# A change to a kernel

A Trainium2 kernel in raw Bass. Each change is traced through the code before it is run; then its result is given, and at the end why.

## The inputs

From the reference program:

~~~python
D_MODEL = 2048
BATCH = 1
SEQ = 256
DEPTH = 1
DEC_BATCH = 8
DEC_SEQ = 16
PAST_LEN = 256
CHUNK = 64
N_META = 16
H_ATT = 4
DQK_ATT = 128
DV_ATT = 256
H_M = 4
DQK_M = 128
DV_M = 256
D_FF = 4 * D_MODEL
N_BUCKETS = 32
MAX_DISTANCE = 128
Q_BLOCK = 128
M_BLOCK = 64
EPS = 1e-6
NEG = -1e30
ATT_QK = H_ATT * 2 * DQK_ATT
ATT_V = H_ATT * DV_ATT
M_QK = H_M * DQK_M
M_V = H_M * DV_M
N_IN = 2 * ATT_QK + ATT_V + 2 * M_QK + M_V + 2 * H_M + M_V
kernel_name = 'hymba_diffattn_mlstm_stream_step'
_drawn_inputs = setup_inputs
def setup_inputs(seed: int = 0) -> dict:
    key = jax.random.key(seed)
    ks = jax.random.split(key, 32)
    f32 = jnp.float32
    def nrm(k, shape, s):
        return s * jax.random.normal(k, shape, f32)
    return {
        'x_prompt': nrm(ks[0], (BATCH, SEQ, D_MODEL), 1.0),
        'x_sample': nrm(ks[1], (DEC_BATCH, DEC_SEQ, D_MODEL), 1.0),
        'cache_k': nrm(ks[2], (DEPTH, DEC_BATCH, PAST_LEN, H_ATT, 2 * DQK_ATT), 1.0),
        'cache_v': nrm(ks[3], (DEPTH, DEC_BATCH, PAST_LEN, H_ATT, DV_ATT), 1.0),
        'state_C': nrm(ks[4], (DEPTH, DEC_BATCH, H_M, DV_M, DQK_M), 1.0),
        'state_n': nrm(ks[5], (DEPTH, DEC_BATCH, H_M, DQK_M), 1.0),
        'state_m': nrm(ks[6], (DEPTH, DEC_BATCH, H_M), 1.0),
        'meta_tokens': nrm(ks[7], (N_META, D_MODEL), 1.0),
        'rel_bias': nrm(ks[8], (N_BUCKETS, H_ATT), 0.5),
        'norm1_g': 1.0 + nrm(ks[9], (DEPTH, D_MODEL), 0.02),
        'w_in': nrm(ks[10], (DEPTH, D_MODEL, N_IN), D_MODEL ** -0.5),
        'b_i': nrm(ks[11], (DEPTH, H_M), 0.1),
        'b_f': 3.0 + nrm(ks[12], (DEPTH, H_M), 0.1),
        'q_norm_g': 1.0 + nrm(ks[13], (DEPTH, DQK_ATT), 0.02),
        'k_norm_g': 1.0 + nrm(ks[14], (DEPTH, DQK_ATT), 0.02),
        'lambda_q1': nrm(ks[15], (DEPTH, DQK_ATT), 0.1),
        'lambda_k1': nrm(ks[16], (DEPTH, DQK_ATT), 0.1),
        'lambda_q2': nrm(ks[17], (DEPTH, DQK_ATT), 0.1),
        'lambda_k2': nrm(ks[18], (DEPTH, DQK_ATT), 0.1),
        'subln_g': 1.0 + nrm(ks[19], (DEPTH, DV_ATT), 0.02),
        'mnorm_g': 1.0 + nrm(ks[20], (DEPTH, M_V), 0.02),
        'w_out': nrm(ks[21], (DEPTH, D_MODEL, D_MODEL), D_MODEL ** -0.5),
        'norm2_g': 1.0 + nrm(ks[22], (DEPTH, D_MODEL), 0.02),
        'w_up': nrm(ks[23], (DEPTH, D_MODEL, D_FF), D_MODEL ** -0.5),
        'w_down': nrm(ks[24], (DEPTH, D_FF, D_MODEL), D_FF ** -0.5),
    }
def setup_inputs(seed=0):
    import zlib
    import numpy as np
    out = dict(_drawn_inputs(seed))
    spreads = {}
    factors = {'q_norm_g': 4.987, 'k_norm_g': 2.852, 'subln_g': 5.732, 'mnorm_g': 8.0, 'norm2_g': 3.436}
    for name, (base, spread) in spreads.items():
        noise = np.random.default_rng([zlib.crc32(name.encode()), seed]).standard_normal(out[name].shape)
        drawn = base * np.exp(spread * noise) if base else spread * noise
        out[name] = __import__('jax').numpy.asarray(drawn.astype(out[name].dtype))
    for name, factor in factors.items():
        out[name] = (out[name] * factor).astype(out[name].dtype)
    return out
~~~

## The kernel

This version passes the check below. Parts that the changes do not touch are left out, as marked.

~~~python
import math
from contextlib import ExitStack
import concourse.bass as bass
from concourse import mybir
P = 128
D = 2048
KT = D // P
SEQ, BD, TD, PAST, META = 256, 8, 16, 256, 16
CHUNK = 64
NH, DQ, DV = 4, 128, 256
DFF = 4 * D
NS = BD * TD
NPR = META + SEQ
TOK = NS + NPR
ROWS = (NS, P, P, NPR - 2 * P)
STARTS = (NPR, 0, P, 2 * P)
SAMPLE = slice(NPR, TOK)
LIVE = slice(META, TOK)
TAIL = ROWS[3]
KEYS = PAST + TD
ATTW = NH * 2 * DQ
N_MQ = 2 * ATTW + NH * DV
N_GATE = N_MQ + 2 * NH * DQ + NH * DV
# ... lines 24 to 31 left out
QKEYS = (P + META, NPR)
# ... lines 33 to 49 left out
X_HALF = (P - META) // 2
# ... lines 51 to 59 left out
STEPS = [x for n in range(BD) for x in (n, ("p", n // 2, n % 2))]
# ... lines 61 to 73 left out
HEAD_AT = (("rows", 0), ("decay", 0), ("scores", 1), ("expo", 1), ("ksw", 1), ("states", 2), ("weigh", 3), ("cn", 4),
           ("take0", 4), ("take1", 5), ("take2", 5), ("take3", 6), ("num", 6), ("hsum", 6), ("cp", 7), ("og", 7),
           ("hroot", 8), ("hturn", 11), ("gate", 11))
EXPO_LATE, EXPO_TAIL = 3 * P, 5 * P
DVX = DV + 2
# ... lines 79 to 91 left out
    last = 4 * (T_HEADS - T_M) - 1
# ... lines 93 to 101 left out
    last = 4 * (T_OUT - T_HEADS - 1)
# ... lines 103 to 112 left out
Y_STARTS = (NPR, META, META + P)
Y_OUT = 2 * len(Y_PLAN)
Y_OUT_SUMMED = 2 * 2 * 4
LAST_IN_BANK = [("nout")] + [(x, *y, NH - 1) for x, y in (("num", (0,)), ("num", (1,)), ("num", (2,)), ("cp", ()),
# ... lines 117 to 128 left out
def plan_banks():
# ... lines 130 to 166 left out
    for _, what, h in HEAD_PLAN:
# ... lines 168 to 177 left out
        elif what == "num":
            for x in range(3):
                u.add(("num", x, h), (4, 0, 1)[x])
# ... lines 181 to 191 left out
def build(nc, x_prompt, x_sample, cache_k, cache_v, state_C, state_n, state_m, meta_tokens, rel_bias, norm1_g,
# ... lines 193 to 198 left out
    with ctx:
# ... lines 200 to 217 left out
        with ExitStack() as s:
            gz = sb("gz", [P, 4 * NH * DV], scope=s)
        with ExitStack() as s:
            av_rows = sb("av_rows", [P, 4, NH * DV], scope=s)
        C_rows = sb("C_rows", [P, BD, 2, P])
        C_T = sb("C_T", [P, BD, DVX])
# ... lines 224 to 229 left out
        o_rows = sb("o_rows", [P, 2, DV])
# ... lines 231 to 241 left out
        m0 = sb("m0", [NH, BD])
        m_out = sb("m_out", [NH, BD + 1])
        cols = sb("cols", [P, 2, 4, NH])
# ... lines 245 to 264 left out
        with ExitStack() as s:
            kc = sb("kc", [P, 2, ATTW], scope=s)
            vc = sb("vc", [P, 2, 2, NH * DV], scope=s)
# ... lines 268 to 277 left out
        with ExitStack() as s:
# ... lines 279 to 282 left out
            k_rows = sb("k_rows", [P, 4, P], scope=s)
            v_rows = sb("v_rows", [P, 4, DVX], scope=s)
            h_rows = sb("h_rows", [P, 3, DV], scope=s)
            k_sw = sb("k_sw", [P, BD, P], scope=s)
            expo = sb("expo", [P, 6 * P], scope=s)
            q_iw = sb("q_iw", [P, BD // 2, 2, 2 * TD], scope=s)
            swm = sb("swm", [P, NH, BD], scope=s)
            k_swp = sb("k_swp", [P, 3, P], scope=s)
            C_pout = sb("C_pout", [P, 2, P], scope=s)
            n_in = sb("n_in", [BD * NH, P], scope=s)
            nT = sb("nT", [P, BD, NH], scope=s)
# ... lines 294 to 296 left out
            bmask = sb("bmask", [P, BD], scope=s)
# ... lines 298 to 309 left out
        def S(name):
            if name not in names:
                names[name] = sem(name)
            return names[name]
# ... lines 314 to 318 left out
        def filled(ins, key):
            ins.then_inc(full[uses[key][0]], 1)
# ... lines 321 to 350 left out
        def split_hi(e, pair, j, after=None):
# ... lines 352 to 362 left out
        def split_lo(e, pair, j, after=None):
# ... lines 364 to 370 left out
        def mm_tile(e, pair, j, hi, lo, before=None, after=None, at=slice(0, TOK), used=None, each=None):
# ... lines 372 to 394 left out
        def mm_out(e, t, after=None):
# ... lines 396 to 442 left out
        def mm_down(e, g, c2, half, tail=False):
# ... lines 444 to 456 left out
            for kq in range(4):
                pair, j = g * KT + 4 * c2 + (T_MLP // 2 + KT // 2 + 2 * half + kq // 2), kq % 2
                for qs in ((0,), (1,), (2, 3)) if tail and kq == 3 else ((0,), (1,), (2,), (3,)):
# ... lines 460 to 470 left out
        def _(e):
# ... lines 472 to 479 left out
            dma(xn[0:META, 1, later], meta_tokens[:, later], "x_small")
            e.wait_ge(S("tail_zero"), 2)
            dma(xn[0:TAIL, 3, later], x_prompt[0, 2 * P - META:SEQ, later], "x_small")
# ... lines 483 to 511 left out
            for h in range(NH):
# ... lines 513 to 515 left out
                for i in range(2):
                    dma(bias_p[:, h, i * QKEYS[0]:i * QKEYS[0] + QKEYS[i]],
                        bass.AP(tensor=bias_rows.tensor, offset=at - META - P * i,
# ... lines 519 to 526 left out
            with nc.allow_non_contiguous_dma("small"):
                dma(m_sample[0].rearrange("b h -> h b"), m_out[:, 0:BD], "m_stored")
                dma(m_prompt[0].rearrange("o h -> h o"), m_out[:, BD:BD + 1], "m_stored")
# ... lines 530 to 533 left out
            dma(vp[2 * P:NPR], av_rows[0:TAIL, 3], "v_stored")
            for b in range(1, BD):
# ... lines 536 to 578 left out
            dma(n_sample[0].rearrange("b h d -> (b h) d"), n_out[0:BD * NH], "n_stored")
            dma(n_prompt[0, 0], n_out[BD * NH:], "n_stored")
# ... lines 581 to 600 left out
        def _(e):
            xs, xp = x_sample.rearrange("b t d -> (b t) d"), x_prompt[0]
            for c in range(4):
                cs, there = slice(4 * c * P, 4 * (c + 1) * P), S(f"x_in{c}")
                if c == 0:
                    e.dma_start(xn[0:META, 1, cs], meta_tokens[:, cs]).then_inc(there, 16)
                e.dma_start(xn[:, 0, cs], xs[:, cs]).then_inc(there, 16)
                if c == 0:
                    e.dma_start(xn[META:META + X_HALF, 1, cs], xp[0:X_HALF, cs]).then_inc(there, 16)
# ... lines 610 to 651 left out
        def _(e):
            e.preload_act_table_set("natural_log_exp_and_others")
            e.dma_start(g1_rows[:], norm1_g[0].rearrange("(k p) -> k p", p=P)).then_inc(S("g1_in"), 16)
            for c in range(4):
                cs = slice(4 * c * P, 4 * (c + 1) * P)
                e.dma_start(xn[:, 2, cs], x_prompt[0, P - META:2 * P - META, cs]).then_inc(S(f"x_in{c}"), 16)
                at = 0 if c else X_HALF
                e.dma_start(xn[META + at:P, 1, cs], x_prompt[0, at:P - META, cs]).then_inc(S(f"x_in{c}"), 16)
                if c == 0:
                    e.wait_ge(S("tail_zero"), 1)
                    e.dma_start(xn[0:TAIL, 3, cs], x_prompt[0, 2 * P - META:SEQ, cs]).then_inc(S("x_in0"), 16)
# ... lines 663 to 670 left out
            def square_rows(r):
                e.activation(gz[0:ROWS[r], 0:D], xn[0:ROWS[r], r], ACT.Square,
                             accum_out=st4[0:ROWS[r], 0, r:r + 1]).then_inc(S("x_squared"), 1)
# ... lines 674 to 706 left out
            def qk_norm(t, q):
                u = t - T_AV
                cols = pair_cols(u)
                if q == 0:
                    if u:
                        done(e, ("n", u - 1, 1))
                    e.activation(n_sq[:, :, cols], zt[:, 2 * u:2 * u + 2, cols], ACT.Square).then_inc(S("n_squared"), 1)
                elif q == 2:
                    read_out(e, ("n", u, 0), ("n", u, 1))
                    e.activation(n_root[:, :, cols], n_mean[:, :, cols], ACT.Ln).then_inc(S("n_logged"), 1)
# ... lines 717 to 719 left out
                    e.activation(n_y[:, :, cols], n_root[:, :, cols], ACT.Exp, scale=-0.5).then_inc(S("n_rooted"), 1)
                    e.wait_ge(S("n_rooted"), u + 1)
                    e.activation(n_root[:, :, cols], n_y[:, :, cols], ACT.Square).then_inc(S("n_y2"), 1)
            for t in range(T_AV, T_M):
                split_hi(e, (t + 1) // 2, (t + 1) % 2, after=lambda q: qk_norm(t, q))
            def att_work():
                for slot, what, n in ATT_PLAN:
                    yield slot
                    step = STEPS[n] if what in ("exp", "turn", *OUT_STEPS) else None
                    if what == "ko":
# ... lines 730 to 735 left out
                        taken(e.activation(ko[0:TAIL, 3], b[0:TAIL, 3 * P:4 * P], ACT.Copy), ("ko", n))
# ... lines 737 to 742 left out
                        e.dma_start(kp[2 * P:NPR, cs], ko[0:TAIL, 3]).then_inc(S("ko_out"), 16)
                    elif what == "keys":
                        i = 2 * n[1]
                        k = take(e, ("kT", n[0], i))
                        if n[0]:
                            done(e, ("s", n[0] - 1, 1))
                        taken(e.activation(kT[:, 2 * i:2 * i + 2].rearrange("p c k -> p (c k)"), k[:], ACT.Copy),
                              ("kT", n[0], i))
                    elif what == "exp":
                        nk = keys_of(step)
                        e.wait_ge(S("neg_max"), n + 1)
                        for c in range(2):
                            last = e.activation(s_sb[:, c, 0:nk], s_sb[:, c, 0:nk], ACT.Exp, bias=smx[:, 1, c:c + 1],
                                                accum_out=smx[:, 2, c:c + 1])
                        last.then_inc(S("p_made"), 1)
                    elif what == "turn":
                        w = take(e, ("w", step))
                        if n >= 2:
                            done(e, ("o", STEPS[n - 2]))
                        parts = w_parts(step)
                        wide = [x for x in parts if x[1] == P]
                        ins = e.activation(wT[:, n % 2, 0:len(wide)].rearrange("p a q -> p (a q)"),
                                           w[:, 0:len(wide) * P], ACT.Copy)
                        if len(wide) < len(parts):
                            x = len(wide)
                            ins = e.activation(wT[0:TAIL, n % 2, x], w[0:TAIL, x * P:(x + 1) * P], ACT.Copy)
                        taken(ins, ("w", step))
                    elif what == "osum":
                        o = take(e, ("o", step))
                        if n >= 2:
                            done(e, ("oT", STEPS[n - 2]))
                        e.activation(o_rows[:, n % 2], o[:, 0:DV], ACT.Square,
                                     accum_out=ocol[:, n % 2, 0:1]).then_inc(S("o_squared"), 1)
                    elif what == "oroot":
                        c = ocol[:, n % 2]
                        e.wait_ge(S("o_meaned"), n + 1)
                        e.activation(c[:, 2:3], c[:, 1:2], ACT.Ln).then_inc(S("o_logged"), 1)
                        e.wait_ge(S("o_logged"), n + 1)
                        e.activation(c[:, 3:4], c[:, 2:3], ACT.Exp, scale=-0.5).then_inc(S("o_rooted"), 1)
                        e.wait_ge(S("o_scaled"), n + 1)
                        o = take(e, ("o", step))
                        taken(e.activation(o_rows[:, n % 2], o[:, 0:DV], ACT.Copy, scale=c[:, 5:6]), ("o", step))
                    elif what == "oturn":
                        b = take(e, ("oT", step))
                        for half in range(2):
                            bh = b[:, half * P:(half + 1) * P]
                            if is_stream(step):
                                at = NPR + step * TD
                                ins = e.activation(zt[:, half:8:2, at:at + TD],
                                                   bh.rearrange("p (h q) -> p h q", q=32)[:, :, 0:TD], ACT.Copy,
                                                   scale=g_sub[:, half:half + 1])
                            else:
                                _, h, i = step
                                at = META + i * P
                                ins = e.activation(zt[:, 2 * h + half, at:at + P], bh, ACT.Copy,
                                                   scale=g_sub[:, half:half + 1])
                        taken(ins, ("oT", step))
            side = Side(att_work())
            for t in range(T_M, T_HEADS):
                split_hi(e, (t + 1) // 2, (t + 1) % 2, after=lambda q: side())
            side.finish()
            def head_work():
                for slot, what, h in HEAD_PLAN:
                    yield slot
                    vo = None if what == "take" else mvo[:, h % 2]
                    if what == "rows":
                        for half in range(2):
                            b = take(e, (f"vn{half}", h))
                            if h:
                                done(e, ("cp", h - 1))
                            e.activation(v_rows[:, 0:3, half * P:half * P + P],
                                         b[:, 0:3 * P].rearrange("p (r n) -> p r n", n=P), ACT.Copy)
                            ins = e.activation(v_rows[0:TAIL, 3, half * P:half * P + P], b[0:TAIL, 3 * P:4 * P],
                                               ACT.Copy)
                            taken(ins, (f"vn{half}", h))
                    elif what == "expo":
                        e.wait_ge(S("expo_pre"), h + 1)
                        for lo, hi_, r, n in ((0, P, 0, P), (P, EXPO_LATE, 1, P),
                                              (EXPO_LATE + P - META, EXPO_TAIL, 2, P),
                                              (EXPO_TAIL + P - TAIL, EXPO_TAIL + P, 3, TAIL)):
                            last = e.activation(expo[0:n, lo:hi_], expo[0:n, lo:hi_], ACT.Exp,
                                                bias=cols[0:n, 0, r, h:h + 1])
                        last.then_inc(S("expo_exp"), 1)
                    elif what == "states":
                        for i in range(4):
                            b = take(e, ("ct", h, i))
                            ins = e.activation(C_T[:, 2 * i:2 * i + 2, 0:DV], b[:].rearrange("p (s d) -> p s d", d=DV),
                                               ACT.Copy)
                            taken(ins, ("ct", h, i))
                    elif what == "hsum":
                        if h:
                            done(e, ("hT", 1, h - 1))
                            e.wait_ge(S("h_scaled"), h)
                        e.wait_ge(S("h_step"), 9 * h + 2)
                        for x in range(3):
                            b = take(e, ("num", x, h))
                            last = e.activation(h_rows[:, x], b[:, 0:DV], ACT.Square, accum_out=hc[:, 0, x:x + 1])
                        last.then_inc(S("h_squared"), 1)
                    elif what == "og":
                        if h:
                            e.wait_ge(S("og_log"), h)
                        e.wait_ge(S(f"mo_in{h % 2}"), 16 * (h // 2 + 1))
                        e.activation(og_abs[:], vo[:, 2:4], ACT.Abs).then_inc(S("og_step"), 1)
                        e.wait_ge(S("og_step"), 3 * h + 1)
                        e.activation(og_abs[:], og_abs[:], ACT.Exp, scale=-1.0).then_inc(S("og_step"), 1)
                        e.wait_ge(S("og_step"), 3 * h + 2)
                        e.activation(og_abs[:], og_abs[:], ACT.Ln, bias=1.0).then_inc(S("og_step"), 1)
                    elif what == "hroot":
                        e.wait_ge(S("h_meaned"), h + 1)
                        e.activation(hc[:, 5], hc[:, 4], ACT.Ln).then_inc(S("h_logged"), 1)
                        e.wait_ge(S("h_logged"), h + 1)
                        e.activation(hc[:, 6], hc[:, 5], ACT.Exp, scale=-0.5).then_inc(S("h_rooted"), 1)
                        e.wait_ge(S("og_log"), h + 1)
                        e.activation(vo[:, 2:4], vo[:, 2:4], ACT.Exp).then_inc(S("og_made"), 1)
                        e.wait_ge(S("h_scaled"), h + 1)
                        for x in range(3):
                            b = take(e, ("num", x, h))
                            taken(e.activation(h_rows[:, x], b[:, 0:DV], ACT.Copy, scale=hc[:, 8, x:x + 1]),
                                  ("num", x, h))
                    elif what == "mix":
                        read_out(e, ("hT", 0, h), ("hT", 1, h))
                        e.wait_ge(w_used, 4 * (T_OUT - 1) + 3 + h // 2)
                        for x in range(2):
                            e.activation(a_hi[:, 8 + 2 * h + x, LIVE], m1[:, h + 4 * x, LIVE],
                                         ACT.Copy).then_inc(S("mix_hi_made"), 1)
                    elif what == "att_mix":
                        e.wait_ge(w_used, 4 * (T_OUT - 1) + h + 1)
                        read_out(e, *[("oT", a) for a in STEPS])
                        for k in range(4 * h, 4 * h + 4):
                            e.activation(a_hi[:, k, LIVE], zt[:, k, LIVE], ACT.Copy).then_inc(S("mix_hi_made"), 1)
# ... lines 873 to 929 left out
        def _(e):
# ... lines 931 to 934 left out
            e.memset(zt[:, 0:8, 0:META], 0.0).then_inc(S("z_set"), 1)
# ... lines 936 to 984 left out
            spans = [(NPR + n * TD, TD) for n in range(BD)] + [(0, NPR)]
            per = lambda x: x[0:NH, SAMPLE].rearrange("h (b t) -> h b t", t=TD)
            def gate(n):
# ... lines 988 to 1007 left out
                elif n == 8:
                    for s_, (at, w) in enumerate(spans):
                        last = e.tensor_tensor_scan(mrow[0:NH, at:at + w], lf[0:NH, at:at + w], ipre[0:NH, at:at + w],
                                                    m0[:, s_:s_ + 1] if s_ < BD else 0.0, ALU.add, ALU.max)
# ... lines 1012 to 1015 left out
                elif n == 11:
                    step(tt(per(swrow), per(arow), per(crow)[:, :, TD - 1:TD].to_broadcast([NH, BD, TD]), ALU.add))
                    step(ts(swrow[0:NH, 0:NPR], arow[0:NH, 0:NPR], crow[0:NH, NPR - 1:NPR], None, ALU.add))
                elif n == 12:
                    tt(iwrow[0:NH, 0:NS].rearrange("h (b t) -> h b t", t=TD), per(crow),
                       m0[:].rearrange("h (b o) -> h b o", o=1).to_broadcast([NH, BD, TD]),
                       ALU.add).then_inc(S("rows_ready"), 1)
                    e.tensor_copy(m_out[:, 0:BD], per(mrow)[:, :, TD - 1]).then_inc(S("m_out_made"), 1)
                    e.tensor_copy(m_out[:, BD:BD + 1], mrow[0:NH, NPR - 1:NPR]).then_inc(S("m_out_made"), 1)
                elif n == 17:
                    b = take(e, "gcols")
                    cols16 = cols[:].rearrange("p a r h -> p (a r) h")
# ... lines 1028 to 1031 left out
                    e.tensor_copy(cols16[0:TAIL, 3], psum16[0:TAIL, 3])
                    taken(e.tensor_copy(cols16[0:TAIL, 7], psum16[0:TAIL, 7]), "gcols")
# ... lines 1034 to 1063 left out
            def qk_norm(t, q):
                u = t - T_AV
                cols = pair_cols(u)
                if q == 0 and u >= 2:
                    take_av(u - 2)
                elif q == 1:
                    for x in range(2):
                        b = take(e, ("n", u, x))
                        ins = ts(n_mean[:, x, cols], b[:, cols], 1.0 / DQ, EPS, ALU.mult, ALU.add)
                        taken(ins, ("n", u, x))
                elif q == 3:
                    e.wait_ge(S("n_y2"), u + 1)
                    stt(n_root[:, :, cols], n_root[:, :, cols], -0.5, n_mean[:, :, cols], ALU.mult,
                        ALU.mult).then_inc(S("n_nwt"), 1)
                    e.wait_ge(S("n_nwt"), 2 * u + 1)
                    stt(n_y[:, :, cols], n_root[:, :, cols], 1.5, n_y[:, :, cols], ALU.add, ALU.mult).then_inc(S("n_nwt"), 1)
                    e.wait_ge(S("n_nwt"), 2 * u + 2)
                    pair = zt[:, 2 * u:2 * u + 2, cols]
                    stt(pair, pair, (g_q if u < 4 else g_k)[:, 0:1], n_y[:, :, cols], ALU.mult,
                        ALU.mult).then_inc(S("n_done"), 1)
            def take_av(n):
# ... lines 1085 to 1087 left out
                taken(e.tensor_copy(av_rows[0:TAIL, 3, cs], b[0:TAIL, 3 * P:4 * P]), ("av", n))
# ... lines 1089 to 1133 left out
            def att_work():
                for slot, what, n in ATT_PLAN:
# ... lines 1136 to 1161 left out
                    elif what == "osum":
                        c = ocol[:, n % 2]
                        e.wait_ge(S("o_squared"), n + 1)
                        ts(c[:, 1:2], c[:, 0:1], 1.0 / DV, EPS, ALU.mult, ALU.add).then_inc(S("o_meaned"), 1)
# ... lines 1166 to 1208 left out
            def decay(h):
                if h:
                    done(e, ("num", 2, h - 1))
                c = cB[:, h]
                e.tensor_copy(C_T[:, :, DV:DVX], nT[:, :, h:h + 1].to_broadcast([P, BD, DVX - DV]))
                tt(expo[:, 0:P], c[:, SAMPLE], gmask[:, 1], ALU.add)
                tt(expo[:, P:2 * P - META], c[:, META:P], gmask[:, 0, META:P], ALU.add)
                e.tensor_copy(expo[:, 2 * P - META:EXPO_LATE], c[:, P:NPR])
                late = EXPO_LATE + P - META
                tt(expo[:, late:late + P], c[:, P:2 * P], gmask[:, 0], ALU.add)
                e.tensor_copy(expo[:, late + P:EXPO_TAIL], c[:, 2 * P:NPR])
                tt(expo[0:TAIL, EXPO_TAIL + P - TAIL:], c[0:TAIL, 2 * P:NPR], gmask[0:TAIL, 0, 0:TAIL],
# ... lines 1221 to 1225 left out
            def weigh(h):
                sx = take(e, ("sx", h))
                e.wait_ge(S("expo_exp"), h + 1)
                tt(expo[:, 0:128], expo[:, 0:128], sx[:, 0:128], ALU.mult)
                late, tail = expo[:, EXPO_LATE + P - META:EXPO_TAIL], expo[0:TAIL, EXPO_TAIL + P - TAIL:]
                tt(late, late, sx[:, 128:272], ALU.mult)
                taken(tt(tail, tail, sx[0:TAIL, 272:288], ALU.mult), ("sx", h))
                sy = take(e, ("sy", h))
                taken(tt(expo[:, P:EXPO_LATE], expo[:, P:EXPO_LATE], sy[:, META:NPR], ALU.mult), ("sy", h))
            def state_keys(h):
                read_out(e, ("kn", h))
                if h:
                    done(e, ("cp", h - 1))
                tt(k_sw[:], k_rows[:, 0:1].to_broadcast([P, BD, P]),
                   swm[:, h].rearrange("p (s o) -> p s o", o=1).to_broadcast([P, BD, P]), ALU.mult)
                for r in range(2):
                    ts(k_swp[:, r], k_rows[:, r + 1], cols[:, 1, r + 1, h:h + 1], None, ALU.mult)
                ts(k_swp[0:TAIL, 2], k_rows[0:TAIL, 3], cols[0:TAIL, 1, 3, h:h + 1], None,
                   ALU.mult).then_inc(S("k_sw_made"), 1)
            one_h = S("h_step")
            def h_step(ins, h, n):
                ins.then_inc(one_h, 1)
                e.wait_ge(one_h, 9 * h + n)
            def h_mean(h):
                if h:
                    read_out(e, *[("num", x, h - 1) for x in range(3)])
                for x in range(3):
                    b = take(e, ("num", x, h))
                    ins = ts(hc[:, 1, x:x + 1], b[:, DV:DV + 1], -1.0, emcol[:, x, h:h + 1], ALU.mult, ALU.max)
                h_step(ins, h, 1)
                for x in range(3):
                    d = hc[:, 1, x:x + 1]
                    ins = tt(d, bank[uses["num", x, h][0]][:, DV:DV + 1], d, ALU.max)
                h_step(ins, h, 2)
                h_step(e.reciprocal(hc[:, 2], hc[:, 1]), h, 3)
                h_step(tt(hc[:, 3], hc[:, 2], hc[:, 2], ALU.mult), h, 4)
                e.wait_ge(S("h_squared"), h + 1)
                h_step(tt(hc[:, 3], hc[:, 3], hc[:, 0], ALU.mult), h, 5)
                ts(hc[:, 4], hc[:, 3], 1.0 / DV, EPS, ALU.mult, ALU.add).then_inc(S("h_meaned"), 1)
            def h_newton(h):
                e.wait_ge(S("h_rooted"), h + 1)
                h_step(tt(hc[:, 7], hc[:, 6], hc[:, 6], ALU.mult), h, 6)
                h_step(tt(hc[:, 7], hc[:, 7], hc[:, 4], ALU.mult), h, 7)
                h_step(ts(hc[:, 7], hc[:, 7], -0.5, 1.5, ALU.mult, ALU.add), h, 8)
                h_step(tt(hc[:, 7], hc[:, 7], hc[:, 6], ALU.mult), h, 9)
                tt(hc[:, 8], hc[:, 7], hc[:, 2], ALU.mult).then_inc(S("h_scaled"), 1)
            def new_state(h, i):
                b = take(e, ("cn", h, i))
                for half in range(2):
                    for x in range(2):
                        s_, at = 2 * i + x, (2 * half + x) * P
                        ins = stt(C_rows[:, s_, half], C_rows[:, s_, half],
                                  iwB[:, h, TD * s_ + TD - 1:TD * s_ + TD], b[:, at:at + P], ALU.mult, ALU.add)
                taken(ins, ("cn", h, i))
            def new_rest(h):
                b = take(e, ("cp", h))
                if h:
                    e.wait_ge(S("Cp_stored"), 16 * h)
                e.tensor_copy(C_pout[:].rearrange("p a d -> p (a d)"), b[:, 0:DV]).then_inc(S("Cp_made"), 1)
                tt(n_new[:, 0:BD, h], nT[:, :, h], iwB[:, h, TD - 1::TD], ALU.mult).then_inc(S("n_decayed"), 1)
                e.wait_ge(S("n_decayed"), h + 1)
                tt(n_new[:, 0:BD, h], n_new[:, 0:BD, h], b[:, DV:DV + BD], ALU.add)
                taken(e.tensor_copy(n_new[:, BD, h:h + 1], b[:, DV + BD:DV + BD + 1]), ("cp", h))
            def enter():
# ... lines 1290 to 1299 stand in the diff
                e.wait_ge(S("swm_made"), 1)
                read_out(e, "nT")
            def head_work():
                for slot, what, h in HEAD_PLAN:
                    yield slot
                    vo = None if what == "take" else mvo[:, h % 2]
                    if what == "enter":
                        enter()
                    elif what == "att_mix":
                        for k in range(4 * h, 4 * h + 4):
                            e.wait_ge(S("mix_hi_made"), k + 1)
                            tt(a_lo[:, k, LIVE], zt[:, k, LIVE], a_hi[:, k, LIVE].bitcast(F32),
                               ALU.subtract).then_inc(S("mix_lo_made"), 1)
                    elif what == "rows":
                        b = take(e, ("kn", h))
                        if h:
                            done(e, ("cp", h - 1))
                        e.tensor_copy(k_rows[:, 0:3], b[:, 0:3 * P].rearrange("p (r n) -> p r n", n=P))
                        taken(e.tensor_copy(k_rows[0:TAIL, 3], b[0:TAIL, 3 * P:4 * P]), ("kn", h))
                    elif what == "decay":
                        decay(h)
                    elif what == "weigh":
                        weigh(h)
                    elif what == "hsum":
                        h_mean(h)
                    elif what == "hroot":
                        h_newton(h)
                    elif what == "ksw":
                        state_keys(h)
                    elif what == "take":
                        new_state(*h)
                    elif what == "cp":
                        new_rest(h)
                    elif what == "og":
                        e.wait_ge(S("og_step"), 3 * h + 3)
                        stt(vo[:, 2:4], vo[:, 2:4], 0.0, og_abs[:], ALU.min, ALU.subtract).then_inc(S("og_log"), 1)
                    elif what == "gate":
                        e.wait_ge(S("og_made"), h + 1)
                        for x in range(2):
                            b = take(e, ("hT", x, h))
                            ins = stt(m1[:, h + 4 * x, LIVE], b[:, LIVE], g_m[:, 2 * h + x:2 * h + x + 1],
                                      vo[:, 2 + x, LIVE], ALU.mult, ALU.mult)
                            taken(ins, ("hT", x, h))
                    elif what == "mix":
                        read_out(e, ("hT", 0, h), ("hT", 1, h))
                        for x in range(2):
                            k = 8 + 2 * h + x
                            e.wait_ge(S("mix_hi_made"), k + 1)
                            tt(a_lo[:, k, LIVE], m1[:, h + 4 * x, LIVE], a_hi[:, k, LIVE].bitcast(F32),
                               ALU.subtract).then_inc(S("mix_lo_made"), 1)
                    elif what == "nout":
                        b = take(e, "nout")
                        taken(e.tensor_copy(n_out[:], b[0:9 * NH, 0:P]), "nout")
            stream(T_HEADS, T_OUT2, Side(head_work()))
            e.wait_ge(S("Cp_stored"), 16 * NH)
            e.wait_ge(S("n_stored"), 32)
            def new_x(t, q):
                for k in x2_due(t, q):
                    e.wait_ge(S("x2_hi_made"), k + 1)
                    stt(x2g_lo[:, k, LIVE], x2_bank(k)[:, LIVE], g2[:, k:k + 1], x2g_hi[:, k, LIVE].bitcast(F32),
                        ALU.mult, ALU.subtract).then_inc(S("x2_lo_made"), 1)
# ... lines 1361 to 1431 left out
        def _(e):
            def mm(out, lhsT, rhs, start, stop):
                return e.matmul(out, lhsT, rhs, start=start, stop=stop, skip_group_check=True)
            def turn(key, blocks):
# ... lines 1436 to 1439 left out
                filled(last, key)
            def row_blocks(tile):
                return [(r * P, tile[:, STARTS[r]:STARTS[r] + ROWS[r]]) for r in range(4)]
            e.wait_ge(S("consts"), 3)
            def turn_x(ks):
                for k in ks:
# ... lines 1446 to 1449 left out
                    filled(last, ("xT", k))
# ... lines 1451 to 1466 left out
            for r in range(4):
                last = mm(b[:, STARTS[r]:STARTS[r] + ROWS[r]], ones[:], diag[:, r, 0:ROWS[r]], True, True)
            filled(last, "rstd")
            e.wait_ge(S("gw_lo_made"), 1)
            b = fill(e, "gates")
            for k in range(KT):
                mm(b[:, 0:TOK], gw_hi[:, 8 * k:8 * k + P], a_hi[:, k], k == 0, False)
                mm(b[:, 0:TOK], gw_hi[:, 8 * k:8 * k + P], a_lo[:, k], False, False)
                last = mm(b[:, 0:TOK], gw_lo[:, 8 * k:8 * k + P], a_hi[:, k], False, k == KT - 1)
            filled(last, "gates")
            def gate_work():
                for slot, what, n in GATE_PLAN:
                    yield slot
                    if what == "lam":
                        e.wait_ge(S("lam_prod"), 1)
                        b = fill(e, "lam")
                        filled(mm(b[:, 0:2], ones[:], lamp[:], True, True), "lam")
                    elif what == "rb":
                        e.wait_ge(S("rb_b_made"), 1)
                        for h in range(NH):
                            rows = slice(BUCKETS * h, BUCKETS * (h + 1))
                            b = fill(e, ("rb", h, n))
                            filled(mm(b[:, 0:NPR], rb_b[rows], oh[rows, NPR * n:NPR * (n + 1)], True, True), ("rb", h, n))
                    elif n == 17:
                        e.wait_ge(S("rows_exp"), 3)
                        b = fill(e, "gcols")
                        for x, at in enumerate((NPR, META, META + P)):
                            e.transpose(b[0:P, 32 + NH * x:32 + NH * (x + 1)], emrow[0:NH, at:at + P], ident[0:NH, 0:NH])
                        for a, row in enumerate((arow, swrow)):
                            for r in range(4):
                                last = e.transpose(b[0:ROWS[r], 4 * (4 * a + r):4 * (4 * a + r) + NH],
                                                   row[0:NH, STARTS[r]:STARTS[r] + ROWS[r]], ident[0:NH, 0:NH])
                        filled(last, "gcols")
# ... lines 1500 to 1506 left out
            def qk_sums(t, q):
# ... lines 1508 to 1510 left out
                elif q == 1:
                    e.wait_ge(S("n_squared"), u + 1)
                    for x in range(2):
                        b = fill(e, ("n", u, x))
                        filled(mm(b[:, pair_cols(u)], ones[:], n_sq[:, x, pair_cols(u)], True, True), ("n", u, x))
# ... lines 1516 to 1518 left out
            def turn_rows(key, tile):
# ... lines 1520 to 1522 left out
                filled(last, key)
            for t in range(T_AV, T_M):
                mm_tile(e, t // 2, t % 2, a_hi, a_lo, after=lambda q: qk_sums(t, q))
            def scores(n, b):
                if is_stream(b):
                    read_out(e, *[("kT", b, i) for i in range(4)])
                for c in range(2):
                    s_ = fill(e, ("s", b, c))
                    if is_stream(b):
                        q0 = NPR + b * TD
                        for h in range(NH):
# ... lines 1534 to 1536 left out
                            mm(out[:, 0:PAST], q, kT[:, hc], True, True)
                            last = mm(out[:, PAST:KEYS], q, zt[:, 8 + hc, q0:q0 + TD], True, True)
                    else:
                        _, h, i = b
                        hc, q0 = 2 * h + c, META + i * P
                        last = mm(s_[:, 0:QKEYS[i]], zt[:, hc, q0:q0 + P], zt[:, 8 + hc, 0:QKEYS[i]], True, True)
                    filled(last, ("s", b, c))
            def turn_weights(n, b):
# ... lines 1545 to 1547 left out
                    src = w_new[:, b % 2] if at is None else w_sb[:, n % 2, at:at + width]
                    last = e.transpose(w[0:width, x * P:(x + 1) * P], src, ident[:])
                filled(last, ("w", b))
            def out(n, b):
                o = fill(e, ("o", b))
                read_out(e, ("w", b))
                parts = w_parts(b)
                if is_stream(b):
                    e.wait_ge(S(f"vc_in{b % 2}"), 16 * (b // 2 + 1))
                    for x, (at, width) in enumerate(parts):
                        for h in range(NH):
                            cs = slice(h * DV, (h + 1) * DV)
                            v = av_rows[:, 0, cs] if at is None else vc[:, b % 2, x, cs]
                            last = mm(o[32 * h:32 * h + 32, 0:DV], wT[:, n % 2, x, 32 * h:32 * h + 32], v,
                                      x == 0, x == 2)
                else:
                    _, h, i = b
                    for x, (at, width) in enumerate(parts):
                        last = mm(o[:, 0:DV], wT[0:width, n % 2, x], av_rows[0:width, 1 + x, h * DV:(h + 1) * DV],
                                  x == 0, x == len(parts) - 1)
                filled(last, ("o", b))
            def turn_out(n, b):
                read_out(e, ("o", b))
                turn(("oT", b), [(half * P, o_rows[:, n % 2, half * P:(half + 1) * P]) for half in range(2)])
            def att_work():
                for slot, what, n in ATT_PLAN:
                    yield slot
                    if what == "av":
                        turn_av(n)
                    elif what == "ko":
                        e.wait_ge(S("n_done"), 5 + n // 2)
                        turn_rows(("ko", n), zt[:, 8 + n])
                    elif what == "keys":
                        b, part = n
                        e.wait_ge(S("kc_in"), 16 * (b + 1))
                        for i in (2 * part, 2 * part + 1):
                            turn(("kT", b, i), [(x * P, kc[:, x % 2, (2 * i + x // 2) * P:(2 * i + x // 2 + 1) * P])
                                                for x in range(4)])
                    elif what == "scores":
                        e.wait_ge(S("n_done"), 8)
                        scores(n, STEPS[n])
                    elif what == "turn":
                        turn_weights(n, STEPS[n])
                    elif what == "out":
                        out(n, STEPS[n])
                    elif what == "oturn":
                        turn_out(n, STEPS[n])
            side = Side(att_work())
            for t in range(T_M, T_HEADS):
                mm_tile(e, t // 2, t % 2, a_hi, a_lo, at=LIVE if live_only(t) else slice(0, TOK), after=lambda q: side())
            side.finish()
            def numerators(h):
                read_out(e, ("vn0", h), ("vn1", h), ("sx", h), ("sy", h), *[("ct", h, i) for i in range(4)])
                e.wait_ge(S("q_iw_made"), h + 1)
                s_cols, late, tail = expo[:, 0:P], EXPO_LATE, EXPO_TAIL
                b = fill(e, ("num", 0, h))
                mm(b[:, 0:DVX], s_cols, v_rows[:, 0], True, False)
                for x in range(2):
                    for j in range(4):
                        ins = mm(b[32 * j:32 * j + 32, 0:DVX], q_iw[:, j, x], C_T[:, 2 * j + x], False, x == 1)
# ... lines 1608 to 1618 stand in the diff
                    turn(("hT", x, h), [(at, h_rows[:, r, x * P:(x + 1) * P])
                                        for r, at in enumerate((NPR, META, META + P))])
            def new_state(h):
                e.wait_ge(S("k_sw_made"), h + 1)
                banks = [fill(e, ("cn", h, i)) for i in range(4)]
                for half in range(2):
                    for i in range(4):
                        rows = slice(32 * i, 32 * i + 32)
                        last = mm(banks[i][:, 2 * half * P:2 * (half + 1) * P], v_rows[rows, 0, half * P:(half + 1) * P],
                                  k_sw[rows, 2 * i:2 * i + 2].rearrange("p s d -> p (s d)"), True, True)
                        if half:
                            filled(last, ("cn", h, i))
            def new_rest(h):
# ... lines 1632 to 1644 stand in the diff
                    yield slot
                    if what == "enter":
                        e.wait_ge(acc_free, T_M + 8)
                        e.wait_ge(S("ml_in"), 16 * 5)
                        turn("nT", [(0, n_in[:])])
                    elif what == "rows":
                        e.wait_ge(S(f"mv_in{h % 2}"), 16 * (h // 2 + 1))
                        turn_rows(("kn", h), m1[:, 4 + h])
                        for x in range(2):
                            turn_rows((f"vn{x}", h), mvo[:, h % 2, x])
                    elif what == "scores":
                        q, k = m1[:, h], m1[:, 4 + h]
                        b = fill(e, ("sx", h))
                        mm(b[:, 0:128], k[:, SAMPLE], q[:, SAMPLE], True, True)
                        mm(b[:, 128:272], k[:, 128:256], q[:, 128:272], True, True)
                        filled(mm(b[0:TAIL, 272:288], k[:, 256:272], q[:, 256:272], True, True), ("sx", h))
                        b = fill(e, ("sy", h))
                        filled(mm(b[:, META:NPR], k[:, 0:128], q[:, META:272], True, True), ("sy", h))
                    elif what == "states":
                        e.wait_ge(S("C_in"), 32 * (h + 1))
                        for i in range(4):
                            turn(("ct", h, i), [(x * P, C_rows[:, (4 * i + x) // 2, x % 2]) for x in range(4)])
                    elif what == "num":
                        numerators(h)
                    elif what == "cn":
                        new_state(h)
                    elif what == "cp":
                        new_rest(h)
                    elif what == "hturn":
                        turn_heads(h)
                    elif what == "nout":
                        read_out(e, ("cp", NH - 1))
                        b = fill(e, "nout")
                        filled(e.transpose(b[0:9 * NH, 0:P], n_new[:].rearrange("p b h -> p (b h)"), ident[:]), "nout")
            side = Side(head_work())
            for t in range(T_HEADS, T_OUT):
                mm_tile(e, t // 2, t % 2, a_hi, a_lo, at=LIVE if live_only(t) else slice(0, TOK), after=lambda q: side())
            for t in range(T_OUT, T_OUT2):
                mm_out(e, t, after=lambda t, q: side())
            side.finish()
            def new_x(t, q):
                for k in x2_due(t, q):
                    e.wait_ge(S("y_added"), Y_OUT // 2 + 3 * (k // 4) + 3)
                    if k % 4 == 3:
                        e.wait_ge(S("x2_lo_made"), k - 2 if k < KT - 1 else 12)
                    for r in range(3):
                        last = e.transpose(x2_bank(k)[:, Y_STARTS[r]:Y_STARTS[r] + P], y_rows[:, r, k * P:(k + 1) * P],
                                           ident[:])
                    last.then_inc(S("x2_turned"), 1)
            for t in range(T_OUT2, T_MLP):
                mm_out(e, t, after=new_x)
            def spread_rstd(q):
                if q == 1:
                    e.wait_ge(S("y_diag_made"), 1)
                    for r in range(3):
                        last = mm(bank[0][:, Y_STARTS[r]:Y_STARTS[r] + P], ones[:], n_y[:, 0, r * P:(r + 1) * P], True, True)
                    last.then_inc(S("rstd2_spread"), 1)
            x2_there = lambda k: e.wait_ge(S("x2_lo_made"), k + 1)
            def up_pair(g, i, afters=(None, None), first=False):
                for j in range(2):
# ... lines 1705 to 1720 left out
            for c2 in range(2):
                for half in range(2):
                    mm_down(e, GROUPS - 1, c2, half, tail=c2 == 1 and half == 1)
# ... lines 1724 to 1734 left out
def prompt_mask():
    import numpy as np
    pos = np.arange(NPR)
    chunk = np.where(pos < META, -1, (pos - META) // CHUNK)
    m = np.where(chunk[None, :] <= chunk[:, None], 0.0, NEG).astype(np.float32)
    return m[META:META + 2 * P].reshape(2, P, NPR)
# ... lines 1741 to 1746 left out
def stream_of_row():
    import numpy as np
    return ((np.arange(P)[:, None] // TD) == np.arange(BD)[None, :]).astype(np.float32)
# ... lines 1750 to 1752 left out
OUTS = [(1, SEQ, D), (BD, TD, D), (1, 1, NPR, NH, 2 * DQ), (1, 1, NPR, NH, DV), (1, 1, NH, DV, DQ),
        (1, 1, NH, DQ), (1, 1, NH), (1, BD, TD, NH, 2 * DQ), (1, BD, TD, NH, DV), (1, BD, NH, DV, DQ),
        (1, BD, NH, DQ), (1, BD, NH)]
# ... lines 1756 to 1762 left out
    given.update(onehot=bucket_onehot(), attn_mask=prompt_mask(), gate_mask=mlstm_masks(),
                 stream_mask=stream_of_row())
# ... lines 1765 to 1772 left out
~~~

## The check

Each version is built for the chip and then run in the instruction-level simulator with its race detector on. The run must end, and the outputs must be finite and agree with the reference within bounds. A version can fail by a data race, a semaphore race, a deadlock, NaN or inf, wrong values, a read of memory that it has not written, or a refusal by the build. The simulator fills memory that was never written with NaN and refuses most reads of bytes that still belong to an earlier tile.

## Change 1, to the kernel above

~~~diff
--- before.py
+++ after.py
@@ -1290,10 +1290,15 @@
                 e.wait_ge(S("ml_in"), 16 * 5)
                 b = take(e, "nT")
                 taken(e.tensor_copy(nT[:].rearrange("p b h -> p (b h)"), b[:, 0:BD * NH]), "nT")
-                e.memset(v_rows[:, :, DV:DVX], 1.0)
+                e.memset(v_rows[:, 3], 0.0).then_inc(S("pads_zero"), 1)
+                e.memset(k_rows[:, 3], 0.0).then_inc(S("pads_zero"), 1)
+                e.memset(k_swp[:, 2], 0.0).then_inc(S("pads_zero"), 1)
+                e.memset(expo[:, EXPO_TAIL:], 0.0).then_inc(S("pads_zero"), 1)
+                e.wait_ge(S("pads_zero"), 4)
+                e.memset(v_rows[:, 0:3, DV:DVX], 1.0)
+                e.memset(v_rows[0:TAIL, 3, DV:DVX], 1.0)
                 e.memset(q_iw[:], 0.0)
                 e.memset(expo[:, EXPO_LATE:EXPO_LATE + P - META], 0.0)
-                e.memset(expo[0:TAIL, EXPO_TAIL:EXPO_TAIL + P - TAIL], 0.0)
                 for h in range(NH):
                     last = ts(swm[:, h], bmask[:], cols[:, 1, 0, h:h + 1], None, ALU.mult)
                 last.then_inc(S("swm_made"), 1)
@@ -1608,11 +1613,11 @@
                 filled(ins, ("num", 0, h))
                 b = fill(e, ("num", 1, h))
                 mm(b[:, 0:DVX], expo[:, P:2 * P], v_rows[:, 1], True, False)
-                filled(mm(b[:, 0:DVX], expo[0:META, late:late + P], v_rows[0:META, 2], False, True), ("num", 1, h))
+                filled(mm(b[:, 0:DVX], expo[:, late:late + P], v_rows[:, 2], False, True), ("num", 1, h))
                 b = fill(e, ("num", 2, h))
                 mm(b[:, 0:DVX], expo[:, 2 * P:3 * P], v_rows[:, 1], True, False)
                 mm(b[:, 0:DVX], expo[:, late + P:late + 2 * P], v_rows[:, 2], False, False)
-                filled(mm(b[:, 0:DVX], expo[0:TAIL, tail:tail + P], v_rows[0:TAIL, 3], False, True), ("num", 2, h))
+                filled(mm(b[:, 0:DVX], expo[:, tail:tail + P], v_rows[:, 3], False, True), ("num", 2, h))
             def turn_heads(h):
                 read_out(e, *[("num", x, h) for x in range(3)])
                 for x in range(2):
@@ -1632,13 +1637,11 @@
                 b = fill(e, ("cp", h))
                 for half in range(2):
                     for r in range(1, 4):
-                        n = ROWS[r]
-                        mm(b[:, half * P:(half + 1) * P], v_rows[0:n, r, half * P:(half + 1) * P],
-                           k_swp[0:n, r - 1], half == 0 and r == 1, r == 3)
+                        mm(b[:, half * P:(half + 1) * P], v_rows[:, r, half * P:(half + 1) * P],
+                           k_swp[:, r - 1], half == 0 and r == 1, r == 3)
                 mm(b[:, DV:DV + BD], k_rows[:, 0], swm[:, h], False, True)
                 for r in range(1, 4):
-                    n = ROWS[r]
-                    last = mm(b[:, DV + BD:DV + BD + 1], k_rows[0:n, r], cols[0:n, 1, r, h:h + 1], False, r == 3)
+                    last = mm(b[:, DV + BD:DV + BD + 1], k_rows[:, r], cols[:, 1, r, h:h + 1], False, r == 3)
                 filled(last, ("cp", h))
             def head_work():
                 for slot, what, h in HEAD_PLAN:
~~~

### Trace

1. The diff, hunk by hunk.
- Hunk 1, Vector engine, `enter()`: the ones memset of `v_rows` is split. Four full-partition zero memsets come first (`v_rows[:, 3]`, `k_rows[:, 3]`, `k_swp[:, 2]`, `expo[:, EXPO_TAIL:]`), each incrementing the new semaphore `pads_zero`, followed by a wait for 4. One old memset of `expo` goes.
- Hunk 2, TensorE, `numerators`: the last matmul of `("num", 1, h)` contracts 128 rows instead of 16, and so does the last of `("num", 2, h)`.
- Hunk 3, TensorE, `new_rest`: tail matmuls for `r == 3` read all rows of `v_rows`, `k_swp`, `k_rows` and `cols`.

2. Sizes. `NPR` = 272, so `ROWS` = (128, 128, 128, 16) and `TAIL` = 16. `EXPO_LATE` = 384, `EXPO_TAIL` = 640, and `expo` is 768 wide. `expo[:, EXPO_TAIL:]` is columns 640..767. Every index lies inside its tensor, and no tensor grows.

3. `pads_zero`: four increments of 1, one wait for 4, all on the Vector engine. `enter()` belongs to one plan item, and the total is reached only when all four have completed. The later ones memsets, `v_rows[:, 0:3, DV:DVX]` and `v_rows[0:TAIL, 3, DV:DVX]`, come after that wait, so the overlapping write at slot 3 is ordered. No other printed line uses the name. Closed.

4. Does the dropped memset leave a hole? It covered `expo[0:16, 640:752]`. The new one covers rows 0..127 and columns 640..767. `decay` then writes `expo[0:TAIL, EXPO_TAIL + P - TAIL:]`, columns 752..767 on 16 rows, again for each head. The Exp activation uses `expo[0:n, ...]` with n = 16, and `weigh` multiplies `expo[0:TAIL, 752:]`. Rows 16..127 stay at zero through all four heads. Nothing is missing.

5. `("num", 1, h)`: it reads `expo[:, 384:512]` against `v_rows[:, 2]`. Columns 384..495 are zeroed on all rows by the retained memset. Columns 496..511 come from `tt(expo[:, late:late + P], c[:, P:2 * P], gmask[:, 0], ALU.add)` with late = 496. They stand for queries 128..143 against keys 128..255. Rows 16..127 are keys 144 and up, later than every one of those queries. If `gmask[:, 0]` is the causal mask, as its uses suggest, they become zero after Exp. `sx[:, 128:272]` is finite there, being a product of live columns. `v_rows[:, 2]` is written on 128 rows by the ScalarE copy, with ones at `DV:DVX`. The added terms are zero times finite numbers. The mask's contents are in left-out lines, but the old `("num", 2, h)` matmul already takes this kind of operand on all rows.

6. `("num", 2, h)`: `late + P` = 512 is unchanged. The tail reads `expo[:, 640:768]` and `v_rows[:, 3]`. Rows 16..127 of `v_rows[:, 3]` are zero, including columns 256 and 257, because the ones go only to `0:TAIL`. Zero times zero is added. The values are as before.

7. Is the zero memset of `v_rows[:, 3]` ordered with the other writer? ScalarE writes `v_rows[0:TAIL, 3, half * P:half * P + P]` in its "rows" item for h = 0. It waits on `take(e, ("vn0", 0))`, since `done(e, ("cp", h - 1))` applies only when h > 0. The old memset touched only columns 256 and 257, disjoint from that copy; the new one overlaps columns 0..255. TensorE fills `("vn0", 0)` after `mv_in0` and after the bank is free. An edge from the Vector memset could come through a bank whose previous user the Vector engine took after `enter`, or through matmul tiles between the "enter" and "rows" slots, which wait on the Vector split. The bank plan and the "enter" slot are in left-out lines. No printed wait names `pads_zero` on ScalarE or TensorE. A write-after-write race stays possible.

8. `k_rows[:, 3]` and `k_swp[:, 2]`: the later writers are Vector instructions after the `pads_zero` wait (`k_rows[0:TAIL, 3]` in "rows", `k_swp[0:TAIL, 2]` in `state_keys`). They never touch rows 16..127 again. TensorE reads `k_rows` and `k_swp` in `new_rest`, following `S("k_sw_made")` in `new_state(h)` if the plan puts "cn" first, as `HEAD_AT` does with slot 4 against 7. The increment sits on a later Vector instruction. These bytes are defined.

9. `new_rest`, state part. For r = 3 the operands are `v_rows[:, 3, ...]` and `k_swp[:, 2]`, whose pad rows are zero on both sides. The outputs keep their shapes and the start flag remains on the first matmul. The C state is unaffected.

10. `new_rest`, normaliser part: `mm(b[:, DV + BD:DV + BD + 1], k_rows[:, r], cols[:, 1, r, h:h + 1], False, r == 3)`. For r = 1 and 2 the old code already used 128 rows. For r = 3 it now reads `cols[0:128, 1, 3, h]`. Who writes rows 16..127? `cols16` is the view `p (a r) h`, so (1, 3) is index 7. The printed writer is `cols16[0:TAIL, 7]` from `psum16[0:TAIL, 7]`; index 3 likewise gets 16 rows. The source PSUM rows also stop at 16, since the transpose outputs `b[0:ROWS[r], ...]`. The four new zero memsets do not include `cols`. Lines 1028 to 1031, which would hold the view of the bank and the full-row copies, are left out, as are lines 936 to 984. No printed consumer before this change needed the pad rows: `expo` uses `cols[0:n, 0, r, ...]`, `k_swp` uses `cols[0:TAIL, 1, 3, ...]`, and the old matmul used `0:n`.

11. Do the zeros in `k_rows` rescue it? The contraction over rows 16..127 is 0 times whatever `cols` holds. Zero times NaN is NaN, and each output partition d sums all rows. So all 128 partitions of column 264 of the `cp` bank take in those rows at h = 0. `new_rest` on the Vector engine copies `b[:, DV + BD:DV + BD + 1]` into `n_new[:, BD, h:h + 1]`. "nout" transposes `n_new` through the identity into `n_out`, and `n_out[BD * NH:]` goes to `n_prompt`. With never-written memory filled with NaN, those `cols` rows hold NaN on any schedule by the printed lines, and reading them is a fault.

12. Could `cols` lie over an older buffer with finite bytes? It is allocated without a scope, after the `gz` and `av_rows` scopes have closed. `av_rows` spans 16384 bytes, while `C_rows` (8192) and `C_T` (8256) already use 16448. So `cols` lies past that pair. Other closed scopes in left-out lines are not known.

13. Weighing. The uninitialised pad rows of `cols` in the `r == 3` matmul are a fault on every schedule by the printed lines: a read of memory that the kernel has not written. The overlap of the `v_rows[:, 3]` memset with ScalarE's copy is a possible race, dependent on the hidden plan. The forecast is NaN, with a race second, and a pass only if a left-out line gives those `cols` rows finite values and the plan orders the memset.

Verdict before the run: it produces NaN or inf (chance of passing: 17 in 100).

### Result

The version failed with a data race.

~~~text
RaceCondition: Single-core race (core 0)
WRITE(v_rows) without proper synchronization with prior op WRITE(v_rows) which is DVE instruction #601, but this WRITE is only synchronized with DVE instructions through #600.
Prior Instruction I-4082 : DVE Memset out=[dt.float32@v_rows_set+774:[[1032, 128], [1, 258]]] mode=Const constant=0  update:S[pads_zero]++1
Current Instruction I-1810 : ACT Activation out=[dt.float32@v_rows_set+774:[[1032, 16], [1, 128]]] in=[dt.float32@bank1_set+384:[[512, 16], [1, 128]], 0, 1, 0] func=ActivationFunctionType.Copy  update:S[bank_free1]++1
~~~

## Trying a fix

Step 7 found this race: the prior write, DVE instruction #601, is the `v_rows[:, 3]` memset, and the later one is ScalarE's 16-row "rows" copy at the same offset, 774, ordered only through #600. ScalarE needs a `pads_zero` wait. Step 10's unwritten `cols` rows need zeros too.

~~~diff
--- before.py
+++ after.py
@@ -807,4 +807,5 @@
                     vo = None if what == "take" else mvo[:, h % 2]
                     if what == "rows":
+                        e.wait_ge(S("pads_zero"), 5)
                         for half in range(2):
                             b = take(e, (f"vn{half}", h))
@@ -1024,4 +1025,6 @@
                     e.tensor_copy(m_out[:, BD:BD + 1], mrow[0:NH, NPR - 1:NPR]).then_inc(S("m_out_made"), 1)
                 elif n == 17:
+                    e.memset(cols[:, 1, 3], 0.0).then_inc(S("pads_zero"), 1)
+                    e.wait_ge(S("pads_zero"), 1)
                     b = take(e, "gcols")
                     cols16 = cols[:].rearrange("p a r h -> p (a r) h")
@@ -1295,5 +1298,5 @@
                 e.memset(k_swp[:, 2], 0.0).then_inc(S("pads_zero"), 1)
                 e.memset(expo[:, EXPO_TAIL:], 0.0).then_inc(S("pads_zero"), 1)
-                e.wait_ge(S("pads_zero"), 4)
+                e.wait_ge(S("pads_zero"), 5)
                 e.memset(v_rows[:, 0:3, DV:DVX], 1.0)
                 e.memset(v_rows[0:TAIL, 3, DV:DVX], 1.0)
~~~

ScalarE's copy now follows all five zero memsets: one beside `gcols`, four in `enter()`. The first completes before `cols16[0:TAIL, 7]` is copied, so rows 16..127 hold zeros for `new_rest`. No deadlock is expected, because ScalarE already followed DVE through #600 and the pad memsets wait for no later ScalarE work. The risks left are a hidden overlap of the wider memsets with older buffers and an unexpected order of `gate` and `enter()`. A pass is likely. Chance of passing: 85 in 100.

The patched version passed the check.

The pass confirms that the wait on `pads_zero` ends the race in the simulator; the patched version was not run on a chip. The patch cures it and keeps the whole change. The wait also covers four memsets that the copy does not need. The try calls the `cols` rows unwritten, which rests on left-out lines, and no run tested that memset alone, so its need is not proven. No other printed place needs mending.

## Why change 1 failed

The deciding rule is the Trainium skill's architecture overview: engines run in parallel and are ordered only by semaphores. Before the change the Vector engine wrote only `DV:DVX` of `v_rows`, disjoint from ScalarE's columns 0 to 255, so no order was needed. By that rule a chip could be harmed: a late memset would zero the 16 live value rows. Not run on a chip.

The trace in hindsight. Step 13 went wrong. Step 7 had found the exact pair and that "No printed wait names `pads_zero` on ScalarE or TensorE", yet step 13 ranked it below the `cols` fault as merely "possible", leaving room for an edge from the hidden plan.

The printed code weighed against that: `taken(..., "nT")` comes before the memset in `enter()`, ScalarE's `head_work` has no "enter" branch, `HEAD_AT` puts "rows" at slot 0, and the `done` on `("cp", h - 1)` is skipped for h = 0. The race also touches the first head's first copies, while the `cols` read comes only in `new_rest`, so it would be met first.

Step 11's NaN "on any schedule" is not confirmed: the first run stopped at the race, and the patched version keeps the read but zeroes those `cols` rows first, so no run shows whether they were unwritten.

To carry over. When an initialising memset is widened onto columns that another engine fills, look for a wait, or a chain of waits through other engines, that orders the memset itself against the fill; a bank release issued just before the memset does not cover it.
